# A change to a kernel

A Trainium2 kernel in raw Bass. Each change is traced through the code before it is run; then its result is given, and at the end why.

## The inputs

From the reference program:

~~~python
D_MODEL = 1024
BATCH = 1
SEQ = 256
DEPTH = 1
HEAD_DIM = 64
ATT_WIDTH = D_MODEL // 2
RWKV_WIDTH = D_MODEL - ATT_WIDTH
ATT_HEADS = ATT_WIDTH // HEAD_DIM
RWKV_HEADS = RWKV_WIDTH // HEAD_DIM
MIX_WIDTH = ATT_WIDTH + RWKV_WIDTH
DILATED_PATTERNS = ((128, 1), (512, 4), (2048, 16))
DECAY_LORA = 64
AAA_LORA = 64
GATE_LORA = 128
SHIFT_WIDTH = 3 * RWKV_WIDTH + DECAY_LORA + AAA_LORA + GATE_LORA
IN_WIDTH = 3 * ATT_WIDTH + SHIFT_WIDTH
PEER_N_KEYS = 128
PEER_N_EXPERTS = PEER_N_KEYS * PEER_N_KEYS
PEER_HEADS = 8
PEER_KEY_DIM = 256
PEER_TOPK = 16
PEER_TOKEN_BLOCK = 128
NORM_EPS = 1e-6
LNX_EPS = 64e-5
MASK_VALUE = -1e30
DEPTH_2 = 2
ROPE_THETA = 10000.0
GM_HEADS = D_MODEL // 2 // HEAD_DIM
GM_CHUNK = 128
NSA_HEADS = D_MODEL // 2 // HEAD_DIM
NSA_KV = NSA_HEADS // 4
NSA_HPG = NSA_HEADS // NSA_KV
CMP_LEN = 32
CMP_STRIDE = 16
SEL_BLOCK = 64
SEL_TOPN = 8
WINDOW = 512
Q_BLOCK = 128
POOL_WIDTH = D_MODEL // 2
POOL_WINDOWS = (2, 4, 8, 16)
S5_GROUP_CH = 16
def setup_inputs(seed=0):
    out = dict(first_inputs(seed))
    for name, value in second_inputs(seed + 1).items():
        if name != "x":
            out[name + "_2"] = value
    return out
def setup_inputs(seed=0):
    import zlib
    import numpy as np
    out = dict(_drawn_inputs(seed))
    spreads = {}
    factors = {'norm1_g': 2.911,
     'q_norm_g': 8.0,
     'k_norm_g': 8.0,
     'w_decay_up': 5.082,
     'k_k': 3.239,
     'lnx_g': 5.521,
     'lnx_b': 31.437,
     'norm2_g': 7.29}
    for name, (base, spread) in spreads.items():
        noise = np.random.default_rng([zlib.crc32(name.encode()), seed]).standard_normal(out[name].shape)
        drawn = base * np.exp(spread * noise) if base else spread * noise
        out[name] = __import__('jax').numpy.asarray(drawn.astype(out[name].dtype))
    for name, factor in factors.items():
        out[name] = (out[name] * factor).astype(out[name].dtype)
    return out
~~~

## The kernel

This version passes the check below. Parts that the changes do not touch are left out, as marked.

~~~python
from collections import namedtuple
from contextlib import ExitStack, contextmanager
import numpy as np
import concourse.bass as bass
from concourse import mybir
F32 = mybir.dt.float32
F32R = mybir.dt.float32r
U32 = mybir.dt.uint32
ACT = mybir.ActivationFunctionType
ALU = mybir.AluOpType
AXX = mybir.AxisListType.X
P = 128
S = 256
# ... lines 14 to 16 left out
HD = 64
NH = 8
# ... lines 19 to 21 left out
LINE = 32
# ... lines 23 to 48 left out
HALF = P // 2
LEVELS = (2, 4, 8, 16, 32)
# ... lines 51 to 78 left out
        after = (j > i) if d == 0 else (j < i)
# ... lines 80 to 103 left out
def build(nc, A):
    with ExitStack() as ctx:
        def sb(name, shape, dt=F32, where=ctx):
            return where.enter_context(nc.sbuf_tensor(name, shape, dt))
# ... lines 108 to 123 left out
        ps = ctx.enter_context(nc.psum_tensor("ps", [P, 8, 512], F32))
# ... lines 125 to 131 left out
        sets = [[sem(f"stage{j}_{i}") for i in range(44)] for j in range(2)]
# ... lines 133 to 141 left out
        def stage(clear=()):
            mine, other = sets[stages[0] % 2], sets[1 - stages[0] % 2]
            again = stages[0] > 0
            stages[0] += 1
            with nc.Block() as block:
                if again:
                    @block.gpsimd
                    def _(pool):
                        pool.sem_clear(range(other[0].num, other[0].num + len(other)))
                        if clear:
                            pool.sem_clear(range(clear[0].num, clear[0].num + len(clear)))
                yield block, mine
# ... lines 154 to 175 left out
        def product(out, tile, k, source, start, stop, turns=0, token_major=False, src=None):
# ... lines 177 to 179 left out
            for p, (a, b) in enumerate(((0, 0), (0, 1), (1, 0))):
                left, right = (source[b], w[a]) if token_major else (w[a], source[b])
                last = nc.tensor.matmul(out, left, right, start=(start and p == 0), stop=(stop and p == 2),
                                        skip_group_check=True)
            return last
        def product_both(out, tile, k, source, start, stop):
            n = split_no(tile) % PAIRS
            cols = slice(k * P, (k + 1) * P)
            nc.tensor.matmul(out, wh[:, n, cols], source.rearrange("p a t -> p (a t)"), start=start, stop=stop,
                             skip_group_check=True)
            return nc.tensor.matmul(out[:, 0:S], wl[:, n, cols], source[:, 0, :], start=False, stop=stop,
                                    skip_group_check=True)
        def split_high(act, src, gain, done):
            for k in range(KT):
                nc.scalar.activation(srch[:, k, :], src[:, k, :], ACT.Copy, scale=gain(k) if gain else 1.0
                                     ).then_inc(done, 1)
        def split_low(dve, src, gain, high_part, done):
            for k in range(KT):
                dve.wait_ge(high_part, k + 1)
                nc.vector.scalar_tensor_tensor(srcl[:, k, :], src[:, k, :], gain(k) if gain else 1.0,
                                               srch[:, k, :].bitcast(F32), ALU.mult, ALU.subtract).then_inc(done, 1)
# ... lines 201 to 204 left out
        def mean_square(pe, squared, summed, bank=7):
# ... lines 206 to 209 left out
        def sum_squares(pe, squared, begin, end):
            for k in range(begin, end):
                if squared:
                    pe.wait_ge(squared, k + 1)
                last = nc.tensor.matmul(ps[:, 7, 0:S], mat("ones"), sq[:, k, :], start=(k == 0), stop=(k == KT - 1),
                                        skip_group_check=True)
            return last
        def take_rstd(dve, summed, scaled, root, inverted, bank=7):
# ... lines 218 to 234 left out
        def inc(ins):
            ins.then_inc(table_steps, table_n.one())
# ... lines 237 to 391 left out
        def projection(tmp, names, count, src, evacuate, tok_count=0, tok_evacuate=None, gain=None, copies=False, norm=None,
# ... lines 393 to 407 left out
                def bank(i):
# ... lines 409 to 421 left out
                def scalar(act):
# ... lines 423 to 455 left out
                    begin = tok_count
                    if not tok_count:
                        copy_low(0)
                        begin = 1
# ... lines 460 to 486 left out
                def tensor(pe):
# ... lines 488 to 491 left out
                    for i in range(tok_count):
# ... lines 493 to 495 left out
                        for k in range(KT // 2):
# ... lines 497 to 499 left out
                            for t in range(TT):
                                begins, ends = i % 2 == 0 and k == 0, i % 2 == 1 and k == KT // 2 - 1
# ... lines 502 to 516 left out
                    begin = tok_count
# ... lines 518 to 532 left out
                def vector(dve):
# ... lines 534 to 590 left out
                    begin = tok_count
                    if not tok_count:
                        out(0)
                        begin = 1
# ... lines 595 to 645 left out
        def feed_forward(tmp, names):
# ... lines 647 to 858 left out
            done, squares = counter(), [0]
# ... lines 860 to 961 left out
        def attention(pairs, out, tag, loads=None, given=None):
            NP = len(pairs)
            WIDE = max(sum(u["w"]) for u in pairs)
            ends = [p for p in range(NP) if p == NP - 1 or pairs[p + 1]["j"] != pairs[p]["j"]]
# ... lines 966 to 977 left out
            with ExitStack() as tmp, stage() as (block, (scored, shifted, maxed, exped, probs_ready, turned, turned_back,
# ... lines 979 to 992 left out
                def _(pe):
# ... lines 994 to 1002 left out
                    def turn(p):
                        u = pairs[p]
                        pe.wait_ge(probs_ready, p + 1)
                        for x in range(2):
                            if p:
                                pe.wait_ge(turned_back, 2 * p - 1 + x)
                            for kt, tokens, n, at in blocks(u)[0]:
                                for m, t in enumerate(tokens):
                                    dst = ps[0:n, 4 + x, at + m * P:at + (m + 1) * P]
                                    begin = columns(u, t).start + kt * P
# ... lines 1013 to 1018 left out
                    def mix_in(p):
# ... lines 1020 to 1028 left out
                        for kt, tokens, n, at in blocks(u)[0]:
                            for x in range(2):
                                last = nc.tensor.matmul(ps[x * HD:(x + 1) * HD, 6 + group % 2, tokens[0] * P:S],
# ... lines 1032 to 1034 left out
                                                        skip_group_check=True)
# ... lines 1036 to 1044 left out
                def _(dve):
                    n = counter()
                    def shift(p):
# ... lines 1048 to 1064 left out
                        if small[p]:
                            dve.wait_ge(maxed, 2 * p + 2)
                            each = own.rearrange("p x (t n) -> p x t n", t=TT)
# ... lines 1068 to 1071 left out
                    def weigh(p):
# ... lines 1073 to 1084 left out
                        if u["w"][0] == u["w"][1]:
                            each = own.rearrange("p x (t n) -> p x t n", t=TT)
# ... lines 1087 to 1111 left out
                def _(act):
# ... lines 1113 to 1134 left out
                    def copy_out(group):
                        act.wait_ge(mixed, ends[group] + 1)
# ... lines 1137 to 1145 left out
                    for step in range(NP + 4):
# ... lines 1147 to 1150 left out
                        if step >= 4 and step - 4 in ends:
                            copy_out(ends.index(step - 4))
# ... lines 1153 to 1156 left out
        alpha, beta, kappa, rho = (sb(n, [P, 2, 4, S], where=wkv) for n in ("alpha", "beta", "kappa", "rho"))
# ... lines 1158 to 1162 left out
        def late_slot(i):
            slot = i % LATE_RING
            if i >= ADA_LATE - LATE_MORE:
                return rho[:, i - (ADA_LATE - LATE_MORE)].rearrange("p a t -> p (a t)")
            return (alpha, beta, kappa)[slot // 2][:, slot % 2].rearrange("p a t -> p (a t)")
# ... lines 1168 to 1180 left out
        bias = sb("bias", [P, NH, TT, S], where=attn)
        def load_bias(sp):
            sp.dma_start(mats[:, 1:, :], A["mats"][:, 1:, :]).then_inc(mats_in, 16)
            sp.dma_start(lora, A["lora_up"]).then_inc(lora_in, 16)
            for h in range(NH):
# ... lines 1186 to 1193 left out
        with ExitStack() as tmp, stage() as (block, (squared, summed, scaled, root, inverted, spread, c0_ready, c_ready,
# ... lines 1195 to 1202 left out
            def shifted(i):
                return rho[:, i // 4, i % 4, :] if i < 8 else shift_rest[:, i - 8, :]
            @block.sync
            def _(sp):
                for i in range(LATE_W_IN + LATE_RING, LATE_PREP):
                    late_load(sp, i)
                sp.wait_ge(table_in, 16 * NH)
# ... lines 1210 to 1254 left out
            def _(dve):
# ... lines 1256 to 1282 left out
                for b, name in enumerate(("q_norm_g", "k_norm_g")):
                    cols = slice(1024 * b, 1024 * b + 1024)
# ... lines 1285 to 1307 left out
        v_tok = vtok
# ... lines 1309 to 1315 left out
        ends = sb("ends", [P, 2, 4, 2], where=feat)
        with stage() as (block, (squashed, g_squashed, raised_w, raised_a, sig_w, sig_a, v, omka_ready, sq_ready, summed,
                                 kk_ready, kk_root, kk_inverted, spread, kk_scaled, kd_in, kb_ready, cum_done, exps,
                                 carry_in, late_copied, late_turned, mod_in, gated, g_done, bonus_sum, v_turned, v_copied,
# ... lines 1320 to 1335 left out
            def _(pe):
# ... lines 1337 to 1340 left out
                def decay_bias(d, c):
                    nc.tensor.matmul(ps[:, W_BANK[d] + c, :], mat("ones")[0:1, :],
                                     decay_row[0:1, 2 * d:2 * d + 2, :].rearrange(flat), start=True, stop=False,
                                     skip_group_check=True)
                def decay_product(d, c):
                    nc.tensor.matmul(ps[:, W_BANK[d] + c, :], zT[0:64, 20, c * P:(c + 1) * P], lora[0:64, d, :],
                                     start=False, stop=True, skip_group_check=True).then_inc(raised_w, 1)
# ... lines 1348 to 1353 left out
                def turn_chunk(bank, src, c):
                    for j in range(4):
                        last = nc.tensor.transpose(ps[:, bank, j * P:(j + 1) * P], src[:, j, c * P:(c + 1) * P],
# ... lines 1357 to 1403 left out
                pe.wait_ge(g_done, 1)
# ... lines 1405 to 1418 left out
            def _(act):
# ... lines 1420 to 1437 left out
                for d in range(2):
# ... lines 1439 to 1443 left out
                    nc.scalar.activation(chunks(rho[:, d]), own, ACT.Exp, scale=-sign).then_inc(exps, 1)
                    nc.scalar.activation(chunks(alpha[:, d]), other, ACT.Exp, scale=-sign if d == 0 else DECAY
                                         ).then_inc(exps, 1)
                    nc.scalar.activation(ends[:, d], ps[:, CUM_BANK:CUM_BANK + 4, P - 1:3 * P + 1:2 * P + 1], ACT.Copy
# ... lines 1448 to 1451 left out
                nc.scalar.activation(gT[:, :, :].rearrange(flat), both, ACT.Copy).then_inc(g_done, 1)
                act.wait_ge(carry_in, 2)
                nc.scalar.activation(carry[:, :, :], carry[:, :, :], ACT.Exp, scale=-DECAY)
                for c in range(TT):
                    act.wait_ge(v_turned, c + 1)
                    nc.scalar.activation(v_tok[:, c, :], ps[:, (0, 7)[c], :], ACT.Copy).then_inc(v_copied, 1)
# ... lines 1458 to 1461 left out
            def _(dve):
                n = counter()
                def carry_over(d):
                    dve.wait_ge(ends_in, d + 1)
                    nc.vector.tensor_tensor(carry[:, d, :], ends[:, d, :, 0], ends[:, d, :, 1], ALU.subtract
                                            ).then_inc(carry_in, 1)
                def scaled_by_decay(d):
# ... lines 1469 to 1473 left out
                    nc.vector.tensor_tensor(rho[:, d], rho[:, d], rT, ALU.mult)
                    dve.wait_ge(exps, 3 * d + 3)
                    nc.vector.tensor_tensor(alpha[:, d], alpha[:, d], kk[:, :, :], ALU.mult)
# ... lines 1477 to 1519 left out
        states = [sb(f"state{d}", [P, NH, HD], where=solve) for d in range(2)]
        cross = sb("cross", [P, NH, HALF], where=solve)
        Y, Lm = ([sb(f"{n}{d}", [P, NH, HALF], where=solve) for d in range(2)] for n in ("prod", "lower"))
        def full(tensor, at):
            return tensor[:, at:at + 4, :].rearrange("p a (b t) -> p (a b) t", t=P)
        def halved(tensor, at):
            return tensor[:, at:at + 2, :].rearrange("p a (b t) -> p (a b) t", t=HALF)
        MT, N1 = [full(hT, 0), full(sq, 0)], [full(hT, 4), full(sq, 4)]
        N2 = [full(zT, 0), full(zT, 8)]
        LT, X, XT = [halved(zT, 4), halved(zT, 12)], [halved(zT, 6), halved(zT, 14)], [halved(mix, 4), halved(mix, 6)]
        G, SA = LT, X
        heads = "p h t -> p (h t)"
        def half_mat(name, d, part=slice(0, P)):
            return mats[part, MAT[name], d * HALF:(d + 1) * HALF]
        def every_head(m, n=NH):
            return m.unsqueeze(1).broadcast_to([m.shape[0], n, m.shape[1]])
        def place_of(h):
            return h % 2 * 4 + h // 2
        def rows(h):
            return slice(HD * (h % 2), HD * (h % 2) + HD)
        def half_rows(b):
            return slice(HALF * b, HALF * b + HALF)
# ... lines 1542 to 1548 stand in the diff
                xt_masked = each[38:40]
                Y_BANK, X_BANK, XT_BANK, G_BANK = ((b, 4 + b) for b in range(4))
                LAST = len(LEVELS) - 1
                def bank_heads(d, b, n=HALF):
                    return ps[:, 4 * d + b, 0:NH * HALF].rearrange("p (h t) -> p h t", t=n)
                @block.tensor
                def _(pe):
                    def block(d, bank, to, left, right, of, at):
                        return nc.tensor.matmul(ps[half_rows(to), bank, at * HALF:(at + 1) * HALF],
                                                left[half_rows(of), at, :], right[half_rows(of), at, :], start=True,
                                                stop=True)
                    def lower_product(d):
                        for at in range(NH):
# ... lines 1562 to 1564 left out
                    def inverse_products(d, last_level):
                        for at in range(NH):
                            for b in range(2):
                                if not last_level:
                                    x_last = block(d, X_BANK[d], b, XT[d], Y[d], 1 - b, at)
                                last = block(d, XT_BANK[d], 1 - b, Y[d], XT[d], 1 - b, at)
                            if at == NH - 1 and not last_level:
                                x_last.then_inc(x_done[d], 1)
                        last.then_inc(xt_done[d], 1)
                    def extra(lv, q):
                        left, right = ((kappa, alpha), (beta, rho), (kappa, rho))[lv]
                        turn = 2 * lv + q
                        if turn:
                            for d in range(2):
                                pe.wait_ge(masked[d], turn)
                        for j in range(4):
                            for d in range(2):
                                r = rows(q ^ d)
                                last = nc.tensor.matmul(ps[:, G_BANK[d], j * P:(j + 1) * P], left[r, d, j, cols[d]],
                                                        right[r, d, j, cols[d]], start=True, stop=True)
                        last.then_inc(extra_done, 1)
                    def of_states(bank, left, swapped):
                        for d in range(2):
                            both_heads = states[d][:, :, :].rearrange("p (q j) e -> p j q e", q=2)
                            for j in range(4):
                                for b in range(2) if swapped else (None,):
                                    r = slice(0, P) if b is None else half_rows(1 - b)
                                    tokens = cols[d] if b is None else slice(cols[d].start + b * HALF,
                                                                             cols[d].start + (b + 1) * HALF)
# ... lines 1594 to 1618 stand in the diff
                                                    beta[rows(h), d, h // 2, cols[d]],
                                                    alpha[rows(h), d, h // 2, cols[d]], start=True, stop=True)
                        last.then_inc(lt_done, 1)
                        for j in range(4):
                            for n, (left, right) in enumerate(((alpha, beta), (beta, alpha))):
                                for h in (2 * j, 2 * j + 1):
                                    for b in range(2):
                                        mine = slice(chunk[d] * P + b * HALF, chunk[d] * P + (b + 1) * HALF)
                                        last = nc.tensor.matmul(
                                            ps[half_rows(b ^ n), 4 * d + 2 + h % 2, (4 * n + j) * HALF:(4 * n + j + 1) * HALF],
                                            left[rows(h), d, j, mine], right[rows(h), d, j, mine], start=True, stop=True)
                        last.then_inc(x0_done, 1)
                    for lv in range(len(LEVELS)):
                        for d in range(2):
                            if lv == 0:
                                pe.wait_ge(cross_ready[d], 1)
# ... lines 1635 to 1640 stand in the diff
                                    pe.wait_ge(xt_masked[e], 1)
                                extra(0, 0)
# ... lines 1643 to 1654 stand in the diff
                            inverse_products(d, lv == LAST)
                        if lv < 3:
                            extra(lv, 1)
                    for b, turn in ((0, 0), (1, 1)):
                        for d in range(2):
                            r, other = half_rows(d ^ b), half_rows(1 - (d ^ b))
                            if turn == 0:
                                pe.wait_ge(xt_ready[d], len(LEVELS) + 1)
                                pe.wait_ge(early_ready[d], 1)
                            else:
                                pe.wait_ge(late_ready[d], 1)
                            for at in range(NH):
                                last = nc.tensor.matmul(ps[r, Y_BANK[d], at * HALF:(at + 1) * HALF], XT[d][other, at, :],
                                                        G[d][other, at, :], start=True, stop=True)
                            last.then_inc(u_done[d], 1)
                        if turn == 0:
                            for d in range(2):
                                early = half_rows(d)
                                pe.wait_ge(sa_ready[d], 1)
                                for at in range(NH):
                                    last = nc.tensor.matmul(ps[early, G_BANK[d], at * HALF:(at + 1) * HALF],
                                                            cross[early, at, :], SA[d][early, at, :], start=False,
                                                            stop=True, skip_group_check=True)
# ... lines 1678 to 1686 stand in the diff
                                hv = slice(h * HD, (h + 1) * HD)
                                dst = ps[rows(h), XT_BANK[d], h // 2 * HD:(h // 2 + 1) * HD]
                                nc.tensor.matmul(dst, bk_tok[:, d, 0, hv], SA[d][:, place_of(h), :], start=True, stop=False)
                                last = nc.tensor.matmul(dst, bk_tok[:, d, 1, hv], v_tok[:, chunk[d], hv], start=False,
                                                        stop=True)
                            last.then_inc(state_ready[d], 1)
                @block.scalar
                def _(act):
                    for d in range(2):
                        early, late = half_rows(d), half_rows(1 - d)
                        act.wait_ge(lt_done, d + 1)
                        for b in range(2):
                            r = half_rows(b)
# ... lines 1700 to 1705 left out
                    for lv in range(len(LEVELS)):
                        for d in range(2):
                            act.wait_ge(y_done[d], lv + 1)
                            if lv:
                                act.wait_ge(xt_done[d], lv)
                            nc.scalar.activation(Y[d][:, :, :], bank_heads(d, 0), ACT.Copy).then_inc(y_copied[d], 1)
                    for d in range(2):
                        early_at = half_rows(1 - d)
                        act.wait_ge(g_done[d], 1)
# ... lines 1715 to 1717 left out
                    for d in range(2):
                        late_at = half_rows(d)
# ... lines 1720 to 1723 left out
                def _(pool):
# ... lines 1725 to 1730 left out
                    for lv in range(1, len(LEVELS)):
                        for d in range(2):
                            pool.wait_ge(y_done[d], lv)
                            lower(d, LEVELS[lv]).then_inc(level_in[d], 1)
                @block.vector
                def _(dve):
                    def mask_extra(lv, q):
                        dst, mask = ((MT, "strict"), (N1, "upto"), (N2, "upto"))[lv]
                        dve.wait_ge(extra_done, 2 * lv + q + 1)
                        for d in range(2):
                            at = 4 * (q ^ d)
                            nc.vector.tensor_tensor(dst[d][:, at:at + 4, :],
                                                    ps[:, G_BANK[d], :].rearrange("p (h t) -> p h t", t=P),
                                                    every_head(mat(f"{mask}{d}"), 4), ALU.mult).then_inc(masked[d], 1)
                    if first_chunk:
# ... lines 1746 to 1748 left out
                    for d in range(2):
                        dve.wait_ge(x0_done, d + 1)
                        for q in range(2):
                            nc.vector.tensor_tensor(X[d][:, 4 * q:4 * q + 4, :],
                                                    ps[:, 4 * d + 2 + q, 0:4 * HALF].rearrange("p (h t) -> p h t", t=HALF),
# ... lines 1754 to 1758 left out
                        nc.vector.tensor_tensor(XT[d][:, :, :].rearrange("p (q h) t -> p q h t", q=2),
                                                ps[:, 4 * d + 2:4 * d + 4, 4 * HALF:8 * HALF].rearrange(
                                                    "p q (h t) -> p q h t", t=HALF),
                                                half_mat("half_level1", d).unsqueeze(1).unsqueeze(1).broadcast_to(
                                                    [P, 2, 4, HALF]), ALU.mult).then_inc(xt_masked[d], 1)
# ... lines 1764 to 1767 left out
                    for lv in range(len(LEVELS)):
                        if lv < 3:
                            mask_extra(lv, 0)
                        for d in range(2):
                            for matrix, bank, done, ready in ((X, 1, x_done, x_ready), (XT, 2, xt_done, xt_ready)):
                                if matrix is X and lv == LAST:
                                    continue
                                dve.wait_ge(done[d], lv + 1)
                                dve.wait_ge(ready[d], lv + 1)
                                nc.vector.tensor_tensor(matrix[d][:, :, :], matrix[d][:, :, :], bank_heads(d, bank),
                                                        ALU.subtract).then_inc(ready[d], 1)
                        if lv < 3:
                            mask_extra(lv, 1)
                    for turn in range(2):
                        for d in range(2):
                            r = half_rows(d ^ turn)
                            dve.wait_ge(u_done[d], turn + 1)
                            nc.vector.tensor_scalar(SA[d][r, :, :].rearrange(heads), ps[r, Y_BANK[d], :], -1.0, None,
                                                    ALU.mult).then_inc(sa_ready[d], 1)
                    for d in range(2):
                        dve.wait_ge(y_ready[d], 1)
                        mine = ysum[:, chunk[d], :].rearrange("p (j q e) -> p q j e", q=2, e=HD)
                        new = ps[:, X_BANK[d], :].rearrange("p (q j e) -> p q j e", q=2, e=HD)
                        if first_chunk:
# ... lines 1792 to 1794 left out
                    if first_chunk:
# ... lines 1796 to 1803 left out
        with ExitStack() as tmp, stage() as (block, (v, centred, squared, root, normed, turned, root_in, *_)):
# ... lines 1805 to 1860 left out
        best = sb("best", [P, TT, NH, TOPK], where=peer)
        digits = sb("digits", [P, TOPK], where=peer)
        scores = [free[:, :, :].rearrange("p k t -> p (k t)").rearrange("p (s h n) -> p s h n", s=2, h=NH)
# ... lines 1864 to 1866 left out
        HEADS = TT * NH
# ... lines 1868 to 1872 left out
        with ExitStack() as tmp, stage() as (block, (counted, exp_in, exped, gates_done, dotted, gelued, weighed,
# ... lines 1874 to 1900 left out
            sb("beside_srcs2", [P, LINE // 4])
# ... lines 1902 to 1914 left out
            cmp_gate = sb("cmp_gate", [P, TT, NH], where=nsa)
# ... lines 1916 to 1921 left out
            ws = sb("ws", [P, NH, P], where=gates_in)
# ... lines 1923 to 1931 left out
            sb("beside_hid", [P, 3 * LINE // 4], where=tmp_even)
# ... lines 1933 to 1936 left out
            def ahead_of(head):
                return head + 3 if head else NH
# ... lines 1939 to 1975 left out
            def _(pe):
                def query(i):
# ... lines 1978 to 1981 left out
                    def constants():
# ... lines 1983 to 1986 left out
                        for k in range(KT):
                            cols = slice(k * P, (k + 1) * P)
                            nc.tensor.matmul(const_columns(i), wh[:, n, cols], shifts[:, k, :], start=(k == 0),
                                             stop=False, skip_group_check=True)
                            last = nc.tensor.matmul(const_columns(i), wl[:, n, cols], shifts[:, k, :], start=False,
                                                    stop=(k == KT - 1), skip_group_check=True)
# ... lines 1993 to 2036 left out
                def turn(t):
                    pe.wait_ge(query_out, T_QUERY)
                    pe.wait_ge(score_copied, 2 * NH)
# ... lines 2040 to 2044 left out
                for s in range(TT * SLOTS):
# ... lines 2046 to 2049 left out
                    for half in range(2):
                        last = nc.tensor.matmul(y_part(t, half), diag[:, s % DIAGS, :],
                                                row[:, s % ROWS, D + half * 512:D + (half + 1) * 512],
                                                start=(slot == 0), stop=(slot == SLOTS - 1), skip_group_check=True)
# ... lines 2054 to 2065 left out
                    if ahead < NH:
# ... lines 2067 to 2183 left out
            def _(dve):
                n = counter()
                def choose(head, meanwhile):
# ... lines 2187 to 2192 left out
                    def top16(units):
                        for u, (values, out, places) in enumerate(units):
                            settle(u)
                            nc.vector.max(out[:, 0:8], values).then_inc(chosen, n.one())
                        for values, out, places in units:
                            settle(len(units) - 1)
                            nc.vector.max_index(places[:, 0:8], out[:, 0:8], values).then_inc(chosen, n.one())
                        for values, out, places in units:
                            settle(len(units) - 1)
                            nc.vector.match_replace(values, out[:, 0:8], values, -3e38).then_inc(chosen, n.one())
                        for values, out, places in units:
                            settle(len(units) - 1)
                            nc.vector.max(out[:, 8:16], values).then_inc(chosen, n.one())
                        for values, out, places in units:
                            settle(len(units) - 1)
                            nc.vector.max_index(places[:, 8:16], out[:, 8:16], values).then_inc(chosen, n.one())
# ... lines 2209 to 2539 left out
        def double(pool, size, parts, until, first):
# ... lines 2541 to 2543 left out
            each = S5T // parts
            for part in range(parts):
                of = slice(part * each, (part + 1) * each)
# ... lines 2547 to 2626 left out
        def quarter(i):
            return slice(32 * i, 32 * i + 32)
# ... lines 2629 to 2641 left out
        def odd_mixer(tmp, names, came, ffn_written, decay_rows, b_views, work):
# ... lines 2643 to 2679 left out
            def tensor(pe):
# ... lines 2681 to 2693 left out
                def tok(i):
                    pe.wait_ge(tiles_freed, first + FEATURES + i + 1)
                    for k in range(KT // 2):
                        src_k = i % 2 * (KT // 2) + k
                        for t in range(TT):
                            cols = slice(t * P, (t + 1) * P)
# ... lines 2700 to 2709 left out
                def feed(g):
# ... lines 2711 to 2713 left out
                    for c in range(2):
                        for n, (left, odd_step) in enumerate(((s5_b, 1), (s5_bl, 0))):
                            for i in range(4):
                                last = nc.tensor.matmul(ps[:, i, c * PAIRED:(c + 1) * PAIRED], left[quarter(i), g, c, :],
                                                        step_of(g, i, odd_step), start=(n == 0), stop=(n == 1))
                    last.then_inc(fed, 1)
                def read_out(g):
                    terms = ((b1, 0, turned, 2 * g + 1), (b2, 0, turned, 2 * g + 2), (b3, 1, crossed, 2 * g + 1),
                             (b4, 1, crossed, 2 * g + 2))
                    for i in range(4):
                        nc.tensor.matmul(ps[quarter(i), 4 + g, 0:PAIRED], s5_cb[quarter(i), g, :], step_of(g, i, 0),
                                         start=True, stop=False, skip_group_check=True)
                    for n, (b, part, ready, count) in enumerate(terms):
                        pe.wait_ge(ready, count)
                        for i in range(4):
                            nc.tensor.matmul(ps[quarter(i), 4 + g, PAIRED:S], s5_c[:, part, 4 * g + i, :], b[:, i, :],
                                             start=False, stop=(n == 3), skip_group_check=True)
                        for i in range(4):
                            last = nc.tensor.matmul(ps[quarter(i), 4 + g, 1:PAIRED], s5_cl[:, part, 4 * g + i, :],
                                                    b[:, i, 0:PAIRED - 1], start=False, stop=(n == 3),
                                                    skip_group_check=True)
                    last.then_inc(out_ready, 1)
                def pool_of(pair):
                    pe.wait_ge(tok_out, pair + 1)
                    for g in (2 * pair, 2 * pair + 1):
                        chans = slice(g * P, (g + 1) * P)
                        bank = pool_bank(g)
                        nc.tensor.matmul(bank[:, 0:P], ozt[:, 0, chans], band[:, g, 0:P], start=True, stop=True,
                                         skip_group_check=True)
                        nc.tensor.matmul(bank[:, P:S], ozt[:, 1, chans], band[:, g, P:S], start=True, stop=False,
                                         skip_group_check=True)
                        last = nc.tensor.matmul(bank[:, P:P + WIDEST], ozt[:, 0, chans], band[:, g, S:S + WIDEST],
                                                start=False, stop=True, skip_group_check=True)
# ... lines 2747 to 2977 left out
                    tt(b3, zre[:, g % 2], table(wim, g), ALU.mult).then_inc(crossed, 1)
                    tt(b4, zim[:, g % 2], table(wre, g), ALU.mult).then_inc(crossed, 1)
            return Part(sync, scalar, tensor, vector, gpsimd, given, sums_to)
        with ExitStack() as tmp, stage() as (block, names):
            every = iter(names + late)
            def some(n):
                return [next(every) for _ in range(n)]
            def out_names():
                free, high_sem, low_sem, squares, copied, written = some(6)
                return [free, high_sem, low_sem, squares, None, None, None, None, copied, None, None, written, None]
            work = sb("out_low", [P, 2, S], where=tmp), sb("out_whole", [P, 2, S], where=tmp)
# ... lines 2989 to 2994 stand in the diff
                             aside=dict(sync=load_s5, gpsimd=start_tables, vector=lambda dve: None))
            ffn2 = add_layer(gain=norm_w(1, 0), source=srcs2, came=ffn1.given, give=(srcs2, norm_w(1, 1)),
                             aside=dict(sync=lambda sp: None, gpsimd=tables_gpsimd, vector=tables_vector))
            gu, gu_low, hid, *_ = buffers
            more_decay = sb("more_decay", [P, 2, S], where=tmp)
            def by_tiles(tensor):
                return tensor.rearrange("p a t -> p (a t)").rearrange("p (i t) -> p i t", t=PAIRED)
            mixer = odd_mixer(tmp, some(28), ffn2.given, lambda pe: first_banks_written(pe, 2),
                              [by_tiles(part[:, :, :]) for part in (work[1], more_decay)],
                              [by_tiles(part[:, half]) for part in (gu, gu_low) for half in range(2)],
# ... lines 3005 to 3071 left out
def layout(a):
# ... lines 3073 to 3117 left out
    first = (np.arange(P) < HALF).astype(np.float32)[:, None]
# ... lines 3119 to 3144 left out
    slopes = np.exp2(-8.0 * (np.arange(NH, dtype=np.float32) + 1) / NH).astype(np.float32)
# ... lines 3146 to 3177 left out
~~~

## The check

Each version is built for the chip and then run in the instruction-level simulator with its race detector on. The run must end, and the outputs must be finite and agree with the reference within bounds. A version can fail by a data race, a semaphore race, a deadlock, NaN or inf, wrong values, a read of memory that it has not written, or a refusal by the build. The simulator fills memory that was never written with NaN and refuses most reads of bytes that still belong to an earlier tile.

## Change 1, to the kernel above

~~~diff
--- before.py
+++ after.py
@@ -1542,7 +1542,7 @@
         for first_chunk in (True, False):
             chunk = [0, 1] if first_chunk else [1, 0]
             cols = [slice(c * P, c * P + P) for c in chunk]
-            with stage() as (block, (lt_done, x0_done, extra_done, w, *each)):
+            with stage() as (block, (lt_done, x0_done, extra_done, blocks_done, *each)):
                 (lt_ready, cross_ready, level_in, x_ready, xt_ready, y_done, y_copied, x_done, xt_done, masked, g_done,
                  early_ready, u_done, sa_ready, late_done, late_ready, y_ready, state_ready,
                  x0_masked) = (each[2 * i:2 * i + 2] for i in range(19))
@@ -1594,25 +1594,28 @@
                                     nc.tensor.matmul(ps[r, bank[d], :].rearrange("p (q j e) -> p j q e", q=2, e=HD)[:, j],
                                                      left[:, d, j, tokens], both_heads[:, j], start=(j == 0), stop=False,
                                                      skip_group_check=True)
-                    def triangles(bank, matrix, right, begun, swapped, ends):
-                        def put(d, h, of, t, begin):
-                            at = place_of(h)
-                            return nc.tensor.matmul(ps[half_rows(1 - t if swapped else t), bank[d], at * HD:(at + 1) * HD],
-                                                    matrix[d][of, at, t * HALF:(t + 1) * HALF], right(d, h)[of], start=begin,
-                                                    stop=ends, skip_group_check=True)
-                        for h in range(NH):
-                            begin = h == 0 and not begun
-                            put(0, h, slice(0, P), 1, begin)
-                            put(1, h, slice(0, P), 0, begin)
-                            first = put(0, h, half_rows(0), 0, begin)
-                            second = put(1, h, half_rows(1), 1, begin)
-                        return first, second
-                    def values(d, h):
-                        return v_tok[:, chunk[d], h * HD:(h + 1) * HD]
-                    def with_states(bank, left, matrix, swapped):
+                    def block_of_values(bank, matrix, d, h, s, t, swapped, begin):
+                        at = place_of(h)
+                        return nc.tensor.matmul(ps[half_rows(1 - t if swapped else t), bank[d], at * HD:(at + 1) * HD],
+                                                matrix[d][half_rows(s), at, t * HALF:(t + 1) * HALF],
+                                                v_tok[half_rows(s), chunk[d], h * HD:(h + 1) * HD], start=begin, stop=False,
+                                                skip_group_check=True)
+                    def first_blocks(bank, left, matrix, swapped):
                         if not first_chunk:
                             of_states(bank, left, swapped)
-                        return triangles(bank, matrix, values, not first_chunk, swapped, False)
+                        for h in range(NH):
+                            begin = first_chunk and h == 0
+                            last = [block_of_values(bank, matrix, d, h, s, t, swapped, begin)
+                                    for d, s, t in ((1, 1, 0), (0, 0, 0), (0, 1, 1))]
+                        for ins in last:
+                            ins.then_inc(blocks_done, 1)
+                    def second_blocks(bank, matrix, swapped, term):
+                        pe.wait_ge(blocks_done, 3 * term)
+                        for h in range(NH):
+                            block_of_values(bank, matrix, 1, h, 0, 0, swapped, False)
+                            second = block_of_values(bank, matrix, 1, h, 1, 1, swapped, first_chunk and h == 0)
+                            first = block_of_values(bank, matrix, 0, h, 0, 1, swapped, False)
+                        return first, second
                     for d in range(2):
                         for h in range(NH):
                             last = nc.tensor.matmul(ps[:, 4 * d + h % 2, h // 2 * P:h // 2 * P + P],
@@ -1635,6 +1638,12 @@
                             pe.wait_ge(level_in[d], lv + 1)
                             pe.wait_ge(x_ready[d], lv + 1)
                             lower_product(d)
+                            if lv == 3 and d == 0:
+                                for e in range(2):
+                                    pe.wait_ge(masked[e], 6)
+                                first_blocks(G_BANK, alpha, MT, True)
+                            if lv == LAST and d == 0:
+                                first_blocks(X_BANK, rho, N2, False)
                             if lv == 0 and d == 0:
                                 for e in range(2):
                                     pe.wait_ge(x0_masked[e], 2)
@@ -1643,12 +1652,10 @@
                         if lv in (1, 2):
                             extra(lv, 0)
                         elif lv == 3:
-                            for d in range(2):
-                                pe.wait_ge(masked[d], 6)
-                            for last, done in zip(with_states(G_BANK, alpha, MT, True), g_done):
+                            for last, done in zip(second_blocks(G_BANK, MT, True, 1), g_done):
                                 last.then_inc(done, 1)
                         elif lv == LAST:
-                            with_states(X_BANK, rho, N2, False)
+                            second_blocks(X_BANK, N2, False, 2)
                         for d in range(2):
                             pe.wait_ge(y_copied[d], lv + 1)
                             pe.wait_ge(xt_ready[d], lv + 1)
@@ -1678,9 +1685,10 @@
                                 last.then_inc(late_done[d], 1)
                     for d in range(2):
                         pe.wait_ge(sa_ready[d], 2)
-                    for last, ready in zip(triangles(X_BANK, N1, lambda d, h: SA[d][:, place_of(h), :], True, False, True),
-                                           y_ready):
-                        last.then_inc(ready, 1)
+                        for at in range(NH):
+                            last = nc.tensor.matmul(ps[:, X_BANK[d], at * HD:(at + 1) * HD], N1[d][:, at, :],
+                                                    SA[d][:, at, :], start=False, stop=True, skip_group_check=True)
+                        last.then_inc(y_ready[d], 1)
                     if first_chunk:
                         for d in range(2):
                             for h in range(NH):
@@ -2989,6 +2997,7 @@
             def into_xT(i, src):
                 return nc.vector.tensor_tensor(one(xT, i), src, one(xT, i), ALU.add)
             out_even = projection(tmp, out_names(), T_OUT, mix, into_xT, came=from_attention, give=(srcs2, norm_w(0, 2)), work=work)
+            sb("beside_hid_odd", [P, 3 * LINE], where=tmp)
             add_layer, buffers, first_banks_written, inverted = feed_forward(tmp, some(16))
             ffn1 = add_layer(gain=norm_w(0, 2), source=srcs2, came=out_even.given, sums_to=out_even.sums_to,
                              give=(srcs2, norm_w(1, 0)),
~~~

### Trace

1. Hunks in order.
 - Stage tuple: the fourth semaphore, `w`, becomes `blocks_done`.
 - `triangles`, `values` and `with_states` go. `block_of_values`, `first_blocks` and `second_blocks` come in, using K=64 matmuls over half row tiles into `G_BANK` = (3, 7) and `X_BANK` = (1, 5).
 - In the level loop, `first_blocks(G_BANK, alpha, MT, True)` follows `lower_product(0)` at lv 3, behind `masked[e] >= 6`. `first_blocks(X_BANK, rho, N2, False)` follows `lower_product(0)` at lv 4.
 - After the level's first d loop, `second_blocks` replaces `with_states`.
 - The N1 term becomes eight K=128, M=128 matmuls per d, with `y_ready[d]` on the last.
 - `beside_hid_odd`, [128, 96] fp32, 384 bytes per partition, is allocated.

2. Are all nonzero blocks covered? For d=0 the old code used s=0 and s=1 for t=1, and s=0 for t=0. The new first part does (0,0) and (1,1), and the second does (0,1). For d=1 the old code used both s for t=0, and s=1 for t=1. The new first part does s=1,t=0, and the second does (0,0) and (1,1). Three blocks each, the same set as before.

3. Are the start flags right? In the first chunk at h=0, bank 7 gets `begin` on the half for t=0, and bank 3 on both halves. In `second_blocks`, d=1 (1,1) has `first_chunk and h == 0`, which clears the so far untouched t=1 half. The (0,0) and (0,1) blocks have False and land on columns already written for every h, so they accumulate. In the second chunk `of_states` starts at j=0 on all partitions, its j=1 to 3 overwrite their own cleared columns, and the value blocks accumulate. As the Trainium skill's PSUM page states, a start clears bits over the bank and only the quadrants written, so no half disturbs the other. The numbers hold.

4. Can two row tiles write one bank and quadrant together? In the first part, bank 3 gets s=0 in one half and s=1 in the other, and bank 7 gets only s=1. In the second part, d=1 t=0 comes from s=0 after s=1, and d=0 t=1 comes from s=0 after s=1. Between them stands `pe.wait_ge(blocks_done, 3 * term)`. Each `first_blocks` gives three increments, one on the last matmul of each stream: 3 after term 1, 6 after term 2. Term 2's increments are issued after the wait for 3, so no foreign increment can meet it. Closed by that wait.

5. `g_done`: `second_blocks` returns (first, second), d=0 then d=1, zipped with `g_done`. For d=1 the marked (1,1,h=7) follows (0,0,h=7), and matmuls complete in program order. The later cross matmuls run after `early_ready`. The ScalarE lines that give it are partly left out, but its `act.wait_ge(g_done[d], 1)` is printed.

6. Is the early G write at lv 3 safe? Banks 3 and 7 were last written by `extra(2, 1)` and read by `mask_extra(2, 1)`. `masked[d]` gains one per `mask_extra` call, six by the end of VectorE's lv 2. PE waits for `masked[e] >= 6` for both e before writing. VectorE reaches 6 needing only `extra_done` 6 and the lv 2 products, all issued by PE before lv 3. So neither race nor deadlock. MT was complete by turn 2, and the same wait covers N2.

7. Is the early X write at lv 4 safe? The old `with_states(X_BANK, ...)` stood after the whole first d loop, so both `x_ready[0] >= 5` and `x_ready[1] >= 5` had been waited for. Now the order on PE at lv 4 is: d=0 waits `level_in[0] >= 5` and `x_ready[0] >= 5`, then `lower_product(0)`, then `first_blocks(X_BANK, rho, N2, False)`, and only afterwards d=1 waits `x_ready[1] >= 5`. But `first_blocks` writes both directions: its tuple list opens with (1, 1, 0), which goes to `bank[1]` = bank 5.

8. Who still reads bank 5? VectorE at lv 3, with d=1 and matrix X, does `dve.wait_ge(x_done[1], 4)`, `dve.wait_ge(x_ready[1], 4)`, then subtracts `bank_heads(1, 1)`, which is `ps[:, 5, 0:512]`, and increments `x_ready[1]` to 5. The count fits: PE waits for lv+1 at every level, so 1 stands before lv 0, lv 0 gives 2, lv 3 gives 5. VectorE's order at lv 3 is X[0], XT[0], X[1], XT[1]. `x_ready[0]` = 5 is posted by the first of these and says nothing of the third.

9. Does another wait close it? PE's waits before that write:
 - `level_in[0] >= 5` comes from the GpSimd engine after `y_done[0] >= 4`, itself a PE increment at lv 3.
 - `y_copied[1] >= 4` is ScalarE's copy of bank 4.
 - `xt_ready[1] >= 4` is VectorE's lv 2 work.
 - `masked >= 6` is also from lv 2.
 - `blocks_done >= 3` is PE's own.

 None follows VectorE's lv 3 read of bank 5. The body of `lower_product` is partly left out; the changed code shows no wait there for `x_ready[1]`.

10. Do they overlap in time? After PE's last lv 3 `inverse_products(1, ...)`, VectorE may still have XT[0] and X[1] to do, each 512 fp32 elements from PSUM at one per cycle, over half a microsecond each. PE needs only eight small matmuls before its first bank 5 write in the first chunk. That write has `begin` True and overwrites columns 0 to 63 of rows 0 to 63, which VectorE is to subtract. In the second chunk `of_states` overwrites bank 5 after the d=0 part. It is a PSUM write against an unordered read in both chunks, and the skill calls TensorE write with VectorE read on one bank and quadrant a collision.

11. Bank 1 is different: `x_ready[0] >= 5` covers VectorE's read of it, and at lv 4 `inverse_products` skips the X product. Only direction 1 is open.

12. N1 term: `sa_ready[d] >= 2` covers both halves of SA. K=128 adds the zero block that "upto" masks. The index `at` is used alike for N1, SA and the output column, matching `place_of(h)`. `y_ready[d]` rises once. The operands are the same tensors as before. The 384-byte pad is small; the total cannot be formed.

13. Weighing: the blocks, flags, counts and row tile order hold. The fault is the lv 4 write to bank 5 ahead of `x_ready[1] >= 5`. It is missing in the ordering on every schedule, arises in the first chunk already, and comes before any output could be compared. The forecast is a data race on PSUM bank 5 between the PE matmul and VectorE's X[1] subtraction.

Verdict before the run: it fails with a data race (chance of passing: 5 in 100).

### Result

The version failed with a data race.

~~~text
PsumBankConflict: PSUM bank conflict (core 0): PE WRITE(ps) and the earlier DVE READ(ps) both use PSUM bank 5, partitions 0-31, and nothing orders them: the earlier instruction is DVE instruction #228 and engine PE is only synchronized with DVE instructions through #226.
Prior Instruction I-2762 : DVE TensorTensor wait:S[stage1_11]>=4 out=[dt.float32@zT_set+3584:[[5632, 128], [1, 512]]] in=[dt.float32@zT_set+3584:[[5632, 128], [1, 512]], dt.float32@ps_set+2560:[[4096, 128], [1, 512]]] op=AluOpType.subtract  update:S[stage1_11]++1
Current Instruction I-2399 :  PE Matmult out=[dt.float32@ps_set+2560:[[4096, 64], [1, 64]]] in=[dt.float32@vtok_set+66048:[[1024, 64], [1, 64]], dt.float32@zT_set+362496:[[5632, 64], [1, 64]]] start_tensor_calc=True stop_tensor_calc=False tile_size=(64, 64) tile_position=(64, 0) 
~~~

## Trying a fix

Steps 7 to 10 found it: I-2399 is the first-chunk (1, 1, 0) matmul of `first_blocks(X_BANK, rho, N2, False)`. I-2762, DVE #228, is X[1]'s subtraction behind `x_ready[1]` (`stage1_11`) >= 4; PE knows only #226. A repair must order PE after it, keeping the early position.

~~~diff
--- before.py
+++ after.py
@@ -1644,4 +1644,5 @@
                                 first_blocks(G_BANK, alpha, MT, True)
                             if lv == LAST and d == 0:
+                                pe.wait_ge(x_ready[1], lv + 1)
                                 first_blocks(X_BANK, rho, N2, False)
                             if lv == 0 and d == 0:
~~~

The fifth count of `x_ready[1]` is posted by the subtraction that reads bank 5, so the wait orders every write of `first_blocks` after it, in both chunks. It needs only level 3 products that PE has already issued, so no deadlock; X is skipped at `LAST`, so no further count arrives. The early G write already waits for both directions. The unknown space total for `beside_hid_odd` and later code not yet reached remain the risks. Chance of passing: 88 in 100.

The patched version passed the check.

The pass confirms that waiting for `x_ready[1]` to reach 5 orders the early bank 5 writes after their last reader; the patched version was not run on a chip. The first count of `x_ready[1]` is posted in lines left out, so the try takes it from the printed waits that the subtraction posts the fifth. This cures the fault and keeps the early calls. Given up is overlap of the bank 1 blocks with X[1]'s subtraction. The G write needed no mending, and no run tested the `beside_hid_odd` hunk alone.

## Why change 1 failed

The rule comes from the Trainium skill's PSUM page: a TensorE write and a VectorE access to one bank and quadrant must be ordered. Before the change, `with_states(X_BANK, rho, N2, False)` stood after the level's first d loop, so `pe.wait_ge(x_ready[d], lv + 1)` had already run for both directions.

A chip would be exposed too: the page says such overlaps raise `PSUM_COLLISION` and spoil the read.

The trace in hindsight. The forecast was right, and by the real cause. Steps 7 to 9 decided it and hold. Step 10's "eight small matmuls" rests on the partly left-out body of `lower_product`, so that count is unproved: if the body calls `block`, which fills 64 of the 128 rows that ScalarE copies, it takes sixteen. The verdict does not need the count. Step 9 rested on the same body for a missing wait, and the result settles that doubt. Steps 4 and 12 are supported by the patched version, which keeps the split blocks and the N1 form and passes.

To carry over. When a PSUM write moves ahead of waits that stood before it, check for each bank and quadrant it writes that the waits still ahead of it order it after the last access there by another engine. In a per-direction loop, the current direction's wait need not cover the other direction's bank.
